# A change to a kernel

A Trainium2 kernel in Tile. Each change is traced through the code before it is run; then its result is given, and at the end why.

## The inputs

From the reference program:

~~~python
D_MODEL = 1024
BATCH = 1
SEQ = 1024
DEPTH = 1
N_HEADS = 16
HEAD_DIM = 64
ATTN_WIDTH = N_HEADS * HEAD_DIM
KV_LATENT = 128
IDX_HEADS = 8
IDX_DIM = 64
TOPK_MAX = 256
Q_BLOCK = 128
RNN_WIDTH = 1024
RNN_BLOCKS = 16
RNN_BLOCK_DIM = RNN_WIDTH // RNN_BLOCKS
CONV_WIDTH = 4
LRU_C = 8.0
NORM_EPS = 1e-6
SPLITS = (ATTN_WIDTH, KV_LATENT, IDX_HEADS * IDX_DIM, IDX_DIM, IDX_HEADS, ATTN_WIDTH, RNN_WIDTH, RNN_WIDTH, 2 * D_MODEL)
IN_WIDTH = sum(SPLITS)
kernel_name = 'hybrid_dsa_rglru_gated_block'
_drawn_inputs = setup_inputs
def setup_inputs(seed: int = 0) -> dict:
    key = jax.random.key(seed)
    ks = jax.random.split(key, 24)
    f32 = jnp.float32
    def nrm(k, shape, scale):
        return jax.random.normal(k, shape, f32) * scale
    u = jax.random.uniform(ks[20], (DEPTH, RNN_WIDTH), f32, minval=0.9, maxval=0.999)
    return {
        'x': jax.random.normal(ks[0], (BATCH, SEQ, D_MODEL), f32),
        'norm_gain': 1.0 + nrm(ks[1], (DEPTH, D_MODEL), 0.01),
        'w_in': nrm(ks[2], (DEPTH, D_MODEL, IN_WIDTH), D_MODEL ** -0.5),
        'b_merge': nrm(ks[3], (DEPTH, 2 * D_MODEL), 0.01),
        'kv_norm_gain': 1.0 + nrm(ks[4], (DEPTH, KV_LATENT), 0.01),
        'w_uk': nrm(ks[5], (DEPTH, N_HEADS, KV_LATENT, HEAD_DIM), KV_LATENT ** -0.5),
        'w_uv': nrm(ks[6], (DEPTH, N_HEADS, KV_LATENT, HEAD_DIM), KV_LATENT ** -0.5),
        'idx_ln_gain': 1.0 + nrm(ks[7], (DEPTH, IDX_DIM), 0.01),
        'idx_ln_bias': nrm(ks[8], (DEPTH, IDX_DIM), 0.01),
        'w_attn_proj': nrm(ks[9], (DEPTH, ATTN_WIDTH, D_MODEL), ATTN_WIDTH ** -0.5),
        'conv_w': nrm(ks[10], (DEPTH, CONV_WIDTH, RNN_WIDTH), CONV_WIDTH ** -0.5),
        'conv_b': nrm(ks[11], (DEPTH, RNN_WIDTH), 0.01),
        'w_rg_a': nrm(ks[12], (DEPTH, RNN_BLOCKS, RNN_BLOCK_DIM, RNN_BLOCK_DIM), RNN_BLOCK_DIM ** -0.5),
        'b_rg_a': nrm(ks[13], (DEPTH, RNN_WIDTH), 0.01),
        'w_rg_x': nrm(ks[14], (DEPTH, RNN_BLOCKS, RNN_BLOCK_DIM, RNN_BLOCK_DIM), RNN_BLOCK_DIM ** -0.5),
        'b_rg_x': nrm(ks[15], (DEPTH, RNN_WIDTH), 0.01),
        'lru_lambda': jnp.log(u) - jnp.log1p(-u),
        'w_rnn_proj': nrm(ks[16], (DEPTH, RNN_WIDTH, D_MODEL), RNN_WIDTH ** -0.5),
        'w_out': nrm(ks[17], (DEPTH, D_MODEL, D_MODEL), D_MODEL ** -0.5),
        'final_norm_gain': 1.0 + nrm(ks[18], (D_MODEL,), 0.01),
    }
def setup_inputs(seed=0):
    import zlib
    import numpy as np
    out = dict(_drawn_inputs(seed))
    spreads = {}
    factors = {'norm_gain': 3.038,
     'b_merge': 25.393,
     'kv_norm_gain': 8.0,
     'idx_ln_gain': 4.535,
     'idx_ln_bias': 6.169,
     'conv_b': 8.0,
     'b_rg_a': 64.0,
     'b_rg_x': 64.0,
     'final_norm_gain': 33.701}
    for name, (base, spread) in spreads.items():
        noise = np.random.default_rng([zlib.crc32(name.encode()), seed]).standard_normal(out[name].shape)
        drawn = base * np.exp(spread * noise) if base else spread * noise
        out[name] = __import__('jax').numpy.asarray(drawn.astype(out[name].dtype))
    for name, factor in factors.items():
        out[name] = (out[name] * factor).astype(out[name].dtype)
    return out
~~~

## The kernel

This version passes the check below. Parts that the changes do not touch are left out, as marked.

~~~python
from contextlib import ExitStack
import concourse.bass as bass
import concourse.tile as tile
from concourse import mybir
from concourse._compat import with_exitstack
from concourse.masks import make_identity
F32 = mybir.dt.float32
F32R = mybir.dt.float32r
BF16 = mybir.dt.bfloat16
I32 = mybir.dt.int32
AF = mybir.ActivationFunctionType
ALU = mybir.AluOpType
AX = mybir.AxisListType
PSUM = bass.MemoryType.PSUM
P = 128
S = 1024
D = 1024
KT = D // P
NB = S // P
HEADS = 16
HD = 64
IH = 8
TOPK = 256
B0 = TOPK // P
EPS = 1e-6
BIG = 2.0 ** 100
NEG = -3.0e38
SLOPES = [2.0 ** (-(h + 1) / 2.0) for h in range(HEADS)]
G_QIDX, G_MA, G_XR, G_GR, G_MR, G_Q, G_GA = 0, 4, 12, 20, 28, 36, 44
V_BM, V_CW, V_CB, V_BA, V_BX, V_LAM, V_KVG, V_LNG, V_LNB, V_N = 0, 16, 48, 56, 64, 72, 80, 81, 82, 83
def off(b):
    return P * b * (b + 1) // 2
def chunks(n, w=512):
    return [(c, min(w, n - c)) for c in range(0, n, w)]
@with_exitstack
def hybrid_kernel(ctx: ExitStack, tc: tile.TileContext, x, w_b, w_a, w_ap, w_rp, w_o, vecs,
                  gain_in, gain_out, w_uk, w_uv, w_rg, out):
    nc = tc.nc
    pool = lambda name, bufs=1, **k: ctx.enter_context(tc.tile_pool(name=name, bufs=bufs, **k))
    base = pool("base")
    wp = pool("wp", 2)
    ps = pool("ps", 2, space=PSUM)
    def zt(name):
        return ps.tile([P, 512], F32, tag="z", name=name, bufs=3)
    def lt(name):
        return ps.tile([P, 512], F32, tag="l", name=name, bufs=2)
    def tt(name):
        return ps.tile([P, 512], F32, tag="t", name=name, bufs=2)
    def ot(name):
        return ps.tile([P, 512], F32, tag="o", name=name, bufs=1)
    ident = base.tile([P, P], F32, name="ident")
    make_identity(nc, ident)
    vec = base.tile([P, V_N], F32, name="vec")
    nc.sync.dma_start(vec, vecs)
    u_r = [tc.dram_tile([P, S], F32, name=f"u_r{c}") for c in range(8)]
    u_a = [tc.dram_tile([P, S], F32, name=f"u_a{c}") for c in range(8)]
    ga_d = [tc.dram_tile([P, S], F32, name=f"ga_d{c}") for c in range(8)]
    mr_d = [tc.dram_tile([P, S], F32, name=f"mr_d{c}") for c in range(8)]
    def split(hi, lo, raw, eng=None):
        nc.scalar.activation(hi, raw, AF.Copy)
        (eng or nc.gpsimd).tensor_tensor(out=lo, in0=raw, in1=hi.bitcast(F32), op=ALU.subtract)
    def load_w(src, name):
        raw = wp.tile([P, 1024], F32, tag="wraw", name=f"wraw_{name}")
        nc.sync.dma_start(raw, src)
        hi = wp.tile([P, 1024], F32R, tag="whi", name=f"whi_{name}")
        lo = wp.tile([P, 1024], F32R, tag="wlo", name=f"wlo_{name}")
        split(hi, lo, raw)
        return hi, lo
    def three(acc, pairs):
        n = len(pairs)
        for k, (ah, al, bh, bl) in enumerate(pairs):
            nc.tensor.matmul(acc, ah, bh, start=(k == 0), stop=False)
            nc.tensor.matmul(acc, ah, bl, start=False, stop=False)
            nc.tensor.matmul(acc, al, bh, start=False, stop=(k == n - 1))
    def proj(w, rhs, name, cols=((0, 512), (512, 512))):
        hi, lo = w
        rh, rl = rhs
        for c0, n in cols:
            acc = zt(f"z_{name}_{c0}")
            three(acc[:, :n], [(hi[:, k * P:(k + 1) * P], lo[:, k * P:(k + 1) * P],
                                rh[:, k, c0:c0 + n], rl[:, k, c0:c0 + n]) for k in range(KT)])
            yield c0, n, acc[:, :n]
    def rsqrt_mean(pl, ss, n, cnt, tag):
        v = pl.tile([P, n], F32, name=f"v_{tag}", tag=f"v_{tag[:2]}")
        y = pl.tile([P, n], F32, name=f"y_{tag}", tag=f"y_{tag[:2]}")
        t = pl.tile([P, n], F32, name=f"t_{tag}", tag=f"t_{tag[:2]}")
        nc.vector.tensor_scalar(v, ss, 1.0 / cnt, EPS, op0=ALU.mult, op1=ALU.add)
        nc.scalar.activation(t, v, AF.Sqrt)
        nc.vector.reciprocal(y, t)
        nc.vector.tensor_tensor(out=t, in0=y, in1=y, op=ALU.mult)
        nc.vector.tensor_tensor(out=t, in0=t, in1=v, op=ALU.mult)
        nc.vector.tensor_scalar(t, t, -0.5, 1.5, op0=ALU.mult, op1=ALU.add)
        nc.vector.tensor_tensor(out=y, in0=y, in1=t, op=ALU.mult)
        return y
    sp8 = base.tile([P, 8], F32, name="sp8")
    nsp8 = base.tile([P, 8], F32, name="nsp8")
    with tc.tile_pool(name="spp", bufs=1) as spp:
        lam = vec[:, V_LAM:V_LAM + 8]
        nl = spp.tile([P, 8], F32, name="nl")
        ab = spp.tile([P, 8], F32, name="ab")
        e = spp.tile([P, 8], F32, name="e")
        z = spp.tile([P, 8], F32, name="z")
        z2 = spp.tile([P, 8], F32, name="z2")
        h = spp.tile([P, 8], F32, name="h")
        nc.vector.tensor_scalar(nl, lam, -1.0, None, op0=ALU.mult)
        nc.vector.tensor_tensor(out=ab, in0=nl, in1=lam, op=ALU.max)
        nc.scalar.activation(e, ab, AF.Exp, scale=-1.0)
# ... lines 108 to 120 left out
    with ExitStack() as p12:
        xnp = p12.enter_context(tc.tile_pool(name="xnp", bufs=1))
        xh = xnp.tile([P, KT, S], F32R, tag="xh", name="xh")
        xl = xnp.tile([P, KT, S], F32R, tag="xl", name="xl")
        cnh = xnp.tile([P, S], F32R, name="cnh")
        cnl = xnp.tile([P, S], F32R, name="cnl")
        sc = xnp.tile([P, off(NB)], F32, tag="sc", name="sc")
        with tc.tile_pool(name="xprep", bufs=3) as xp:
            gin = xp.tile([P, D], F32, name="gin", bufs=1)
            nc.sync.dma_start(gin, gain_in.partition_broadcast(P))
            for i in range(NB):
                xt = xp.tile([P, D], F32, tag="xt", name=f"xt{i}")
                nc.sync.dma_start(xt, x[i * P:(i + 1) * P, :])
                xn = xp.tile([P, D], F32, tag="xn", name=f"xn{i}", bufs=2)
                ss = xp.tile([P, 1], F32, tag="ss", name=f"ss{i}")
# ... lines 136 to 148 left out
        xhl = (xh, xl)
        with ExitStack() as p1:
            ip = p1.enter_context(tc.tile_pool(name="ip", bufs=1))
            kih = ip.tile([P, S], F32R, name="kih")
            kil = ip.tile([P, S], F32R, name="kil")
            wi = ip.tile([P, NB, IH], F32, name="wi")
            T0 = B0 * P
            qi = [ip.tile([P, S - T0], F32R, name=f"qi{j}") for j in range(IH)]
            with tc.tile_pool(name="ap_", bufs=1) as ap:
                araw = ap.tile([P, KT * 200], F32, name="araw")
                nc.sync.dma_start(araw, w_a)
                ah = ap.tile([P, KT, 200], F32R, name="ah")
                al = ap.tile([P, KT, 200], F32R, name="al")
                split(ah.rearrange("p k n -> p (k n)"), al.rearrange("p k n -> p (k n)"), araw)
                za = ap.tile([P, NB, 200], F32, name="za")
# ... lines 164 to 170 left out
                mu = ap.tile([P, NB], F32, name="mu")
                nc.vector.tensor_reduce(mu, kz, axis=AX.X, op=ALU.add)
                nc.vector.tensor_scalar(mu, mu, 1.0 / HD, None, op0=ALU.mult)
                kc = ap.tile([P, NB, HD], F32, name="kc")
                nc.vector.tensor_tensor(out=kc, in0=kz, in1=mu[:, :, None].to_broadcast([P, NB, HD]),
                                        op=ALU.subtract)
                sq = ap.tile([P, NB, P], F32, name="sq")
                nc.scalar.activation(sq[:, :, :HD], kc, AF.Square)
                kss = ap.tile([P, NB], F32, name="kss")
                nc.vector.tensor_reduce(kss, sq[:, :, :HD], axis=AX.X, op=ALU.add)
                kr = rsqrt_mean(ap, kss, NB, HD, "k")
                kd = ap.tile([P, NB, 2, HD], F32, name="kd")
# ... lines 183 to 185 left out
                kf = ap.tile([P, 512], F32, name="kf")
# ... lines 187 to 199 left out
                css = ap.tile([P, NB], F32, name="css")
                nc.vector.tensor_reduce(css, sq, axis=AX.X, op=ALU.add)
                cr = rsqrt_mean(ap, css, NB, P, "c")
                cn = ap.tile([P, NB, P], F32, name="cn")
# ... lines 204 to 214 left out
            rp = p1.enter_context(tc.tile_pool(name="rp", bufs=4))
            for g in range(IH // 2):
# ... lines 217 to 227 left out
                for j in (2 * g, 2 * g + 1):
                    for b in range(B0, NB):
                        L = P * (b + 1)
                        s = sc[:, off(b):off(b) + L]
                        t0 = (b - B0) * P
                        r = rp.tile([P, S], F32, tag="r", name=f"r{b}_{j}")
# ... lines 234 to 244 left out
            for b in range(NB):
                L = P * (b + 1)
# ... lines 247 to 253 left out
        def recurrence(rn, fill):
            rgr = [rn.tile([P, 2, P], F32, name=f"rgr{e}", bufs=1) for e in range(2)]
            for e in range(2):
                nc.gpsimd.memset(rgr[e], 0.0)
            for g in range(4):
                st = []
                for c in (2 * g, 2 * g + 1):
                    T = lambda nm, dt=F32, w=S: rn.tile([P, w], dt, tag=nm, name=f"{nm}{c}")
# ... lines 262 to 266 left out
                    rgh = rn.tile([P, 2, P], F32R, tag="rgh", name=f"rgh{c}")
                    rgl = rn.tile([P, 2, P], F32R, tag="rgl", name=f"rgl{c}")
# ... lines 269 to 279 left out
                    xch = rn.tile([P, S], F32R, tag="xch", name=f"xch{c}", bufs=1)
                    xcl = rn.tile([P, S], F32R, tag="xcl", name=f"xcl{c}", bufs=1)
# ... lines 282 to 300 left out
                for c, r, ig, sg in st:
                    a = rn.tile([P, S], F32, tag="a", name=f"a{c}")
                    sq = rn.tile([P, S], F32, tag="sq", name=f"sq{c}")
# ... lines 304 to 314 left out
        def topk(kp, kp2):
            nb = NB - B0
            SL = lambda b: sc[:, off(b):off(b) + P * (b + 1)]
            junk = kp.tile([P, S], BF16, name="junk")
            cnt = kp.tile([P, nb], F32, name="cnt")
            thr = kp.tile([P, nb], I32, name="thr")
            fail = kp.tile([P, nb], I32, name="fail")
            def count(thr_of, op):
                for b in range(B0, NB):
                    nc.vector.tensor_scalar(junk[:, :P * (b + 1)], SL(b), thr_of(b - B0), None, op0=op,
                                            op1=ALU.add, accum_out=cnt[:, b - B0:b - B0 + 1])
            count(lambda i: 0.0, ALU.is_ge)
            nc.vector.tensor_scalar(fail, cnt, TOPK - 0.5, -1.0, op0=ALU.is_lt, op1=ALU.mult)
            nc.vector.tensor_scalar(thr, fail, 1 << 30, None, op0=ALU.bitwise_xor)
            thf = thr.bitcast(F32)
            for k in range(30, -1, -1):
                count(lambda i: thf[:, i:i + 1], ALU.is_ge)
                nc.vector.tensor_scalar(fail, cnt, TOPK - 0.5, float(2 ** k), op0=ALU.is_lt, op1=ALU.mult)
                if k:
                    nc.vector.scalar_tensor_tensor(thr, fail, 1 << (k - 1), thr, op0=ALU.bitwise_xor,
                                                   op1=ALU.bitwise_xor)
                else:
                    nc.vector.tensor_tensor(out=thr, in0=thr, in1=fail, op=ALU.bitwise_xor)
            count(lambda i: thf[:, i:i + 1], ALU.is_gt)
            need = kp.tile([P, nb], F32, name="need")
            nc.vector.tensor_scalar(need, cnt, -BIG, TOPK * BIG, op0=ALU.mult, op1=ALU.add)
            ones = kp.tile([P, 1], F32, name="ones")
            nc.gpsimd.memset(ones, 1.0)
            for b in range(B0, NB):
                L = P * (b + 1)
                i = b - B0
                s = SL(b)
                th = thf[:, i:i + 1]
                eq = kp2.tile([P, S], F32, tag="eq", name=f"eq{b}")[:, :L]
                pre = kp2.tile([P, S], F32, tag="pre", name=f"pre{b}")[:, :L]
                dist = kp2.tile([P, S], F32, tag="dist", name=f"dist{b}")[:, :L]
                nc.gpsimd.iota(dist, pattern=[[-1, L]], base=b * P, channel_multiplier=1,
                               allow_small_or_imprecise_dtypes=True)
                nc.vector.tensor_scalar(eq, s, th, BIG, op0=ALU.is_equal, op1=ALU.mult)
                nc.vector.tensor_tensor_scan(pre, ones.to_broadcast([P, L]), eq, 0.0, op0=ALU.mult, op1=ALU.add)
                nc.vector.scalar_tensor_tensor(eq, pre, need[:, i:i + 1], eq, op0=ALU.is_gt, op1=ALU.mult)
                nc.vector.tensor_scalar(s, s, th, BIG, op0=ALU.is_lt, op1=ALU.mult)
                nc.vector.tensor_tensor(out=s, in0=s, in1=eq, op=ALU.add)
                nc.gpsimd.tensor_tensor(out=s, in0=s, in1=dist, op=ALU.add)
        with ExitStack() as p3a:
            kp = p3a.enter_context(tc.tile_pool(name="kp", bufs=1))
            grp = p3a.enter_context(tc.tile_pool(name="grp", bufs=3))
            gr = {}
            def merge_r(n):
                g = gr[n] = grp.tile([P, S], F32, tag="gr", name=f"grm{n}")
                w = load_w(w_b[G_MR + n], f"mr{n}")
                for c0, m, acc in proj(w, xhl, f"mr{n}"):
                    nc.scalar.activation(g[:, c0:c0 + m], acc, AF.Sigmoid,
                                         bias=vec[:, V_BM + 8 + n:V_BM + 9 + n])
            def merge_a(n):
                g = grp.tile([P, S], F32, tag="gr", name=f"ga{n}")
                w = load_w(w_b[G_MA + n], f"ma{n}")
                for c0, m, acc in proj(w, xhl, f"ma{n}"):
                    nc.scalar.activation(g[:, c0:c0 + m], acc, AF.Sigmoid, bias=vec[:, V_BM + n:V_BM + n + 1])
                nc.sync.dma_start(ga_d[n], g)
            with tc.tile_pool(name="rn", bufs=2) as rn:
# ... lines 376 to 378 left out
            urp = p3a.enter_context(tc.tile_pool(name="urp", bufs=1))
            kp2 = p3a.enter_context(tc.tile_pool(name="kp2", bufs=1))
            urh = urp.tile([P, KT, S], F32R, name="urh")
            url = urp.tile([P, KT, S], F32R, name="url")
            for c in range(8):
                raw = wp.tile([P, S], F32, tag="wraw", name=f"ur{c}")
                nc.sync.dma_start(raw, u_r[c])
                split(urh[:, c], url[:, c], raw, nc.vector)
# ... lines 387 to 395 left out
        with tc.tile_pool(name="at", bufs=2) as at:
            vts, qts, kss, uks, os_, sgs = {}, {}, {}, {}, {}, {}
            def values(hp):
                ur = at.tile([P, 2, 2, HD], F32, tag="ur", bufs=1, name=f"uraw{hp}")
                nc.sync.dma_start(ur[:, 0], w_uk[:, 2 * hp:2 * hp + 2])
                nc.sync.dma_start(ur[:, 1], w_uv[:, 2 * hp:2 * hp + 2])
                ukh = at.tile([P, 2, 2, HD], F32R, tag="ukh", bufs=1, name=f"ukh{hp}")
                ukl = at.tile([P, 2, 2, HD], F32R, tag="ukl", bufs=1, name=f"ukl{hp}")
                for e in range(2):
                    split(ukh[:, :, e], ukl[:, :, e], ur[:, 0])
                uks[hp] = (ukh, ukl)
                uvh = at.tile([P, P], F32R, tag="uvh", bufs=1, name=f"uvh{hp}")
                uvl = at.tile([P, P], F32R, tag="uvl", bufs=1, name=f"uvl{hp}")
                split(uvh, uvl, ur[:, 1].rearrange("p h d -> p (h d)"))
                vt = [at.tile([P, NB, P], F32R, tag="vt", name=f"vt{hp}_{e}", bufs=4) for e in range(2)]
                for g in range(2):
                    acc = zt(f"v{hp}_{g}")
                    for i in range(4):
                        s0 = (4 * g + i) * P
                        three(acc[:, i * P:(i + 1) * P], [(cnh[:, s0:s0 + P], cnl[:, s0:s0 + P], uvh, uvl)])
                    av = acc.rearrange("p (i n) -> p i n", i=4)
                    for e in range(2):
                        a, b = e * HD, (1 - e) * HD
                        hi = vt[e][:, 4 * g:4 * g + 4, a:a + HD]
                        nc.scalar.activation(hi, av[:, :, e * HD:(e + 1) * HD], AF.Copy)
                        nc.vector.tensor_tensor(out=vt[e][:, 4 * g:4 * g + 4, b:b + HD],
                                                in0=av[:, :, e * HD:(e + 1) * HD], in1=hi.bitcast(F32),
                                                op=ALU.subtract)
                    for e in range(2):
                        vts[2 * hp + e] = vt[e]
            def queries(hp):
                w = load_w(w_b[G_Q + hp], f"q{hp}")
                qt = [at.tile([P, S], F32R, tag="qt", name=f"qt{hp}_{e}", bufs=3) for e in range(2)]
                for c0, n, acc in proj(w, xhl, f"q{hp}"):
                    for e in range(2):
                        a, b = e * HD, (1 - e) * HD
                        qs = -(HD ** -0.5) / SLOPES[2 * hp + e]
                        hi = qt[e][a:a + HD, c0:c0 + n]
                        nc.scalar.activation(hi, acc[a:a + HD], AF.Copy, scale=qs)
                        nc.vector.scalar_tensor_tensor(qt[e][b:b + HD, c0:c0 + n], acc[a:a + HD], qs,
                                                       hi.bitcast(F32), op0=ALU.mult, op1=ALU.subtract)
                for e in range(2):
                    qts[2 * hp + e] = qt[e]
            def keys(h):
                ukh, ukl = uks[h // 2]
                e = h % 2
                kh = at.tile([P, S], F32R, tag="kh", name=f"kh{h}")
                kl = at.tile([P, S], F32R, tag="kl", name=f"kl{h}")
                for c0, n in chunks(S):
                    acc = zt(f"k{h}_{c0}")
                    three(acc, [(ukh[:, e].rearrange("p u d -> p (u d)"),
                                 ukl[:, e].rearrange("p u d -> p (u d)"),
                                 cnh[:, c0:c0 + n], cnl[:, c0:c0 + n])])
                    nc.scalar.activation(kh[:, c0:c0 + n], acc, AF.Copy)
                    nc.vector.tensor_tensor(out=kl[:, c0:c0 + n], in0=acc,
                                            in1=kh[:, c0:c0 + n].bitcast(F32), op=ALU.subtract)
                kss[h] = (kh, kl)
            def gate(hp):
                w = load_w(w_b[G_GA + hp], f"g{hp}")
                sg = sgs[hp] = at.tile([P, S], F32, tag="sg", name=f"sga{hp}", bufs=1)
                for c0, n, acc in proj(w, xhl, f"g{hp}"):
                    nc.scalar.activation(sg[:, c0:c0 + n], acc, AF.Tanh, scale=0.5)
                    nc.vector.scalar_tensor_tensor(sg[:, c0:c0 + n], sg[:, c0:c0 + n], 1.0, acc,
                                                   op0=ALU.add, op1=ALU.mult)
            def gated(hp):
                o, sg = os_[hp], sgs[hp]
                nc.vector.scalar_tensor_tensor(o, o, 0.5, sg, op0=ALU.mult, op1=ALU.mult)
                if hp + 1 < HEADS // 2:
                    nc.sync.dma_start(u_a[hp], o)
            def attend(h):
                hp, e = divmod(h, 2)
                kh, kl = kss[h]
                vt, qt = vts[h], qts[h]
                if e == 0:
                    os_[hp] = at.tile([P, S], F32, tag="o", name=f"o{hp}", bufs=1)
                o = os_[hp]
                for tg in range(NB // 2):
                    pr = []
                    for b in (2 * tg, 2 * tg + 1):
                        L = P * (b + 1)
                        l = at.tile([P, S], F32, tag="l", name=f"l{h}_{b}", bufs=4)
                        m = at.tile([P, 4], F32, tag="m", name=f"m{h}_{b}", bufs=4)
                        mi = None
                        for ci, (c0, n) in enumerate(chunks(L)):
                            acc = lt(f"l{h}_{b}_{c0}")
                            q = qt[:, b * P:(b + 1) * P]
                            nc.tensor.matmul(acc[:, :n], q, kh[:, c0:c0 + n], start=True, stop=False)
                            nc.tensor.matmul(acc[:, :n], q, kl[:, c0:c0 + n], start=False, stop=True)
                            nc.vector.tensor_tensor_reduce(
                                out=l[:, c0:c0 + n], in0=sc[:, off(b) + c0:off(b) + c0 + n],
                                in1=acc[:, :n], scale=SLOPES[h], scalar=3e38 if mi is None else mi,
                                op0=ALU.add, op1=ALU.min, accum_out=m[:, ci:ci + 1])
                            mi = m[:, ci:ci + 1]
                        nc.scalar.activation(l[:, :L], l[:, :L], AF.Exp, scale=-1.0, bias=mi,
                                             accum_out=m[:, 2:3])
                        nc.vector.reciprocal(m[:, 3:4], m[:, 2:3])
                        nc.vector.tensor_scalar(l[:, :L], l[:, :L], m[:, 3:4], None, op0=ALU.mult)
                        pr.append(l)
                    oacc = ot(f"o{h}_{tg}")
                    for jj in range(tg + 1):
                        last = jj == tg
                        tp = tt(f"pT{h}_{tg}_{jj}")
                        blk = [(2 * jj, 0), (2 * jj, 1), (2 * jj + 1, 1)] if last else \
                            [(2 * jj, 0), (2 * jj, 1), (2 * jj + 1, 0), (2 * jj + 1, 1)]
                        for k, (j, u) in enumerate(blk):
                            nc.tensor.transpose(tp[:, k * P:(k + 1) * P], pr[u][:, j * P:(j + 1) * P], ident)
                        n = len(blk) * P
                        ph = at.tile([P, 512], F32R, tag="ph", name=f"ph{h}_{tg}_{jj}", bufs=4)
                        pl = at.tile([P, 512], F32R, tag="pl", name=f"pl{h}_{tg}_{jj}", bufs=4)
                        nc.scalar.activation(ph[:, :n], tp[:, :n], AF.Copy)
                        nc.vector.tensor_tensor(out=pl[:, :n], in0=tp[:, :n], in1=ph[:, :n].bitcast(F32),
                                                op=ALU.subtract)
                        for q_, t_ in ((0, ph), (1, pl)):
                            st = jj == 0 and q_ == 0
                            nc.tensor.matmul(oacc[:, 0:256], vt[:, 2 * jj, :], t_[:, 0:256],
                                             start=st, stop=False)
                            if last:
                                nc.tensor.matmul(oacc[:, 128:256], vt[:, 2 * jj + 1, :],
                                                 t_[:, 256:384], start=False, stop=(q_ == 1))
                            else:
                                nc.tensor.matmul(oacc[:, 0:256], vt[:, 2 * jj + 1, :],
                                                 t_[:, 256:512], start=False, stop=False)
                    a, b = e * HD, (1 - e) * HD
                    tmp = at.tile([P, 256], F32, tag="otmp", name=f"ot{h}_{tg}")
                    nc.scalar.activation(tmp[a:a + HD], oacc[b:b + HD, 0:256], AF.Copy)
                    nc.vector.tensor_tensor(out=o[a:a + HD, tg * 256:(tg + 1) * 256],
                                            in0=oacc[a:a + HD, 0:256], in1=tmp[a:a + HD], op=ALU.add)
            NP2 = HEADS // 2
            ua = {}
            def recall(cs):
                if not ua:
                    ua[0] = xnp.tile([P, KT, S], F32R, tag="xh", name="uah")
                    ua[1] = xnp.tile([P, KT, S], F32R, tag="xl", name="ual")
                for c in cs:
                    if c == NP2 - 1:
                        raw = os_[c]
                    else:
                        raw = wp.tile([P, S], F32, tag="wraw", name=f"ua{c}")
                        nc.sync.dma_start(raw, u_a[c])
                    split(ua[0][:, c], ua[1][:, c], raw, nc.vector if c == NP2 - 1 else nc.gpsimd)
            values(0)
            queries(0)
            keys(0)
            for hp in range(NP2):
                last = hp + 1 == NP2
                if last:
                    gate(hp)
                attend(2 * hp)
                keys(2 * hp + 1)
                if last:
                    recall(range(NP2 - 1))
                attend(2 * hp + 1)
                if not last:
                    gate(hp)
                gated(hp)
                if not last:
                    values(hp + 1)
                    queries(hp + 1)
                    keys(2 * hp + 2)
            recall([NP2 - 1])
        fp = p12.enter_context(tc.tile_pool(name="fp", bufs=1))
        mh = fp.tile([P, KT, S], F32R, name="mh")
        ml = fp.tile([P, KT, S], F32R, name="ml")
        wo = [None, None]
        woh0 = xnp.tile([P, off(NB)], F32R, tag="sc", name="woh0")
        wo[0] = (woh0[:, :KT * 512].rearrange("p (k n) -> p k n", k=KT), fp.tile([P, KT, 512], F32R, name="wol0"))
        def load_wo(hf):
            hi, lo = wo[hf]
            for c in range(0, KT, 2):
                raw = wp.tile([P, 1024], F32, tag="wraw", name=f"wo{hf}_{c}")
                nc.sync.dma_start(raw, w_o[hf, :, c:c + 2].rearrange("p k n -> p (k n)"))
                split(hi[:, c:c + 2].rearrange("p k n -> p (k n)"),
                      lo[:, c:c + 2].rearrange("p k n -> p (k n)"), raw, nc.vector)
        for n in range(8):
            w = load_w(w_ap[n], f"ap{n}")
            g = fp.tile([P, S], F32, tag="gg", name=f"gg{n}")
            r = fp.tile([P, S], F32, tag="mr", name=f"mrl{n}")
            nc.sync.dma_start(g, ga_d[n])
            nc.sync.dma_start(r, mr_d[n])
            for c0, m, acc in proj(w, (ua[0], ua[1]), f"ap{n}"):
                nc.vector.tensor_tensor(out=g[:, c0:c0 + m], in0=g[:, c0:c0 + m], in1=acc, op=ALU.mult)
# ... lines 577 to 579 left out
        wo1 = xnp.tile([P, 2, KT, 512], F32R, tag="xh", name="wo1")
        wo[1] = (wo1[:, 0], wo1[:, 1])
        load_wo(1)
        y = xnp.tile([P, NB, D], F32, tag="xl", name="y")
        gout = fp.tile([P, D], F32, tag="mr", name="gout")
        nc.sync.dma_start(gout, gain_out.partition_broadcast(P))
        for hf in range(2):
            for i in range(NB):
                xt = fp.tile([P, 512], F32, tag="xt2", name=f"x2_{hf}_{i}", bufs=2)
# ... lines 589 to 593 left out
                if hf:
                    sq = fp.tile([P, D], F32, tag="gg", name=f"fsq{i}")
                    ss = fp.tile([P, 1], F32, tag="ss2", name=f"fss{i}", bufs=2)
# ... lines 597 to 599 left out
                    nc.sync.dma_start(out[i * P:(i + 1) * P, :], y[:, i])
def layout(i):
    import numpy as np
    f = {k: np.asarray(v) for k, v in i.items()}
# ... lines 604 to 606 left out
    q, ckv, qidx, kidx, widx, gat, xr, gr, mg = [part(n) for n in range(9)]
    def groups(m, n=P):
        return m.reshape(KT, P, m.shape[1] // n, n).transpose(2, 1, 0, 3)
    def tile_groups(m):
        g = groups(m)
        return g.reshape(g.shape[0], P, KT * P)
    a = {}
    a['x'] = f['x'][0]
    a['w_b'] = np.concatenate([tile_groups(m) for m in (qidx, mg[:, :1024], xr, gr, mg[:, 1024:], q, gat)])
# ... lines 616 to 618 left out
    a['w_o'] = groups(f['w_out'][0], 512)
# ... lines 620 to 632 left out
TC_KW = dict(schedule_with_timeline_sim=True)
OUT_SHAPE = (1024, 1024)
def kernel(**inputs):
# ... lines 636 to 640 left out
    for name, a in layout(inputs).items():
        arrays[f"in_{name}_dram"] = a
        args.append(nc.dram_tensor(f"in_{name}_dram", a.shape, mybir.dt.from_np(a.dtype), kind="ExternalInput").ap())
    o = nc.dram_tensor("out_0_dram", OUT_SHAPE, mybir.dt.from_np(_np.dtype('float32')), kind="ExternalOutput").ap()
# ... lines 645 to 649 left out
~~~

## The check

Each version is built for the chip and then run in the instruction-level simulator with its race detector on. The run must end, and the outputs must be finite and agree with the reference within bounds. A version can fail by a data race, a semaphore race, a deadlock, NaN or inf, wrong values, a read of memory that it has not written, or a refusal by the build. The simulator fills memory that was never written with NaN and refuses most reads of bytes that still belong to an earlier tile. Tile gives a tile its slot at its first write; tiles of one tag take their slots in the order in which the code first writes them, while other ready work may be reordered; a deadlock over slots is found when the kernel is built.

## Change 1, to the kernel above

~~~diff
--- before.py
+++ after.py
@@ -59,27 +59,39 @@
     def split(hi, lo, raw, eng=None):
         nc.scalar.activation(hi, raw, AF.Copy)
         (eng or nc.gpsimd).tensor_tensor(out=lo, in0=raw, in1=hi.bitcast(F32), op=ALU.subtract)
-    def load_w(src, name):
-        raw = wp.tile([P, 1024], F32, tag="wraw", name=f"wraw_{name}")
+    def load_half(src, name):
+        raw = wp.tile([P, 512], F32, tag="wraw", name=f"wraw_{name}")
         nc.sync.dma_start(raw, src)
-        hi = wp.tile([P, 1024], F32R, tag="whi", name=f"whi_{name}")
-        lo = wp.tile([P, 1024], F32R, tag="wlo", name=f"wlo_{name}")
+        hi = wp.tile([P, 512], F32R, tag="whi", name=f"whi_{name}", bufs=4)
+        lo = wp.tile([P, 512], F32R, tag="wlo", name=f"wlo_{name}", bufs=4)
         split(hi, lo, raw)
         return hi, lo
+    def load_w(src, name):
+        return [load_half(src[:, c:c + 512], f"{name}_{c}") for c in (0, 512)]
     def three(acc, pairs):
         n = len(pairs)
         for k, (ah, al, bh, bl) in enumerate(pairs):
             nc.tensor.matmul(acc, ah, bh, start=(k == 0), stop=False)
             nc.tensor.matmul(acc, ah, bl, start=False, stop=False)
             nc.tensor.matmul(acc, al, bh, start=False, stop=(k == n - 1))
-    def proj(w, rhs, name, cols=((0, 512), (512, 512))):
-        hi, lo = w
+    def proj_steps(w, rhs, name, evac, cols=((0, 512), (512, 512)), ks=range(KT)):
         rh, rl = rhs
         for c0, n in cols:
-            acc = zt(f"z_{name}_{c0}")
-            three(acc[:, :n], [(hi[:, k * P:(k + 1) * P], lo[:, k * P:(k + 1) * P],
-                                rh[:, k, c0:c0 + n], rl[:, k, c0:c0 + n]) for k in range(KT)])
-            yield c0, n, acc[:, :n]
+            acc = zt(f"z_{name}_{c0}")[:, :n]
+            for k in ks:
+                wh, wl = (t[:, k % 4 * P:(k % 4 + 1) * P] for t in w[k // 4])
+                xh_, xl_ = rh[:, k, c0:c0 + n], rl[:, k, c0:c0 + n]
+                nc.tensor.matmul(acc, wh, xh_, start=(k == 0), stop=False)
+                nc.tensor.matmul(acc, wh, xl_, start=False, stop=False)
+                nc.tensor.matmul(acc, wl, xh_, start=False, stop=(k == KT - 1))
+                yield 3
+            evac(c0, n, acc)
+    def proj(w, rhs, name, cols=((0, 512), (512, 512))):
+        for c0, n in cols:
+            done = []
+            for _ in proj_steps(w, rhs, name, lambda *a: done.append(a), ((c0, n),)):
+                pass
+            yield done[0]
     def rsqrt_mean(pl, ss, n, cnt, tag):
         v = pl.tile([P, n], F32, name=f"v_{tag}", tag=f"v_{tag[:2]}")
         y = pl.tile([P, n], F32, name=f"y_{tag}", tag=f"y_{tag[:2]}")
@@ -381,9 +393,10 @@
             urh = urp.tile([P, KT, S], F32R, name="urh")
             url = urp.tile([P, KT, S], F32R, name="url")
             for c in range(8):
-                raw = wp.tile([P, S], F32, tag="wraw", name=f"ur{c}")
-                nc.sync.dma_start(raw, u_r[c])
-                split(urh[:, c], url[:, c], raw, nc.vector)
+                for c0 in (0, 512):
+                    raw = wp.tile([P, 512], F32, tag="wraw", name=f"ur{c}_{c0}")
+                    nc.sync.dma_start(raw, u_r[c][:, c0:c0 + 512])
+                    split(urh[:, c, c0:c0 + 512], url[:, c, c0:c0 + 512], raw, nc.vector)
             for n in range(8):
                 g = gr[n]
                 w = load_w(w_rp[n], f"rp{n}")
@@ -393,9 +406,13 @@
                 if n + 3 < 8:
                     merge_r(n + 3)
             topk(kp, kp2)
-        with tc.tile_pool(name="at", bufs=2) as at:
-            vts, qts, kss, uks, os_, sgs = {}, {}, {}, {}, {}, {}
-            def values(hp):
+        NP2 = HEADS // 2
+        uah = {}
+        with ExitStack() as p2:
+            at = p2.enter_context(tc.tile_pool(name="at", bufs=2))
+            p2.enter_context(tc.manual_schedule(engines={mybir.EngineType.PE}))
+            vts, qts, kss, uks, os_, sgs, ws = {}, {}, {}, {}, {}, {}, {}
+            def load_kv(hp):
                 ur = at.tile([P, 2, 2, HD], F32, tag="ur", bufs=1, name=f"uraw{hp}")
                 nc.sync.dma_start(ur[:, 0], w_uk[:, 2 * hp:2 * hp + 2])
                 nc.sync.dma_start(ur[:, 1], w_uv[:, 2 * hp:2 * hp + 2])
@@ -403,16 +420,19 @@
                 ukl = at.tile([P, 2, 2, HD], F32R, tag="ukl", bufs=1, name=f"ukl{hp}")
                 for e in range(2):
                     split(ukh[:, :, e], ukl[:, :, e], ur[:, 0])
-                uks[hp] = (ukh, ukl)
                 uvh = at.tile([P, P], F32R, tag="uvh", bufs=1, name=f"uvh{hp}")
                 uvl = at.tile([P, P], F32R, tag="uvl", bufs=1, name=f"uvl{hp}")
                 split(uvh, uvl, ur[:, 1].rearrange("p h d -> p (h d)"))
+                uks[hp] = (ukh, ukl, uvh, uvl)
+            def values(hp):
+                uvh, uvl = uks[hp][2:]
                 vt = [at.tile([P, NB, P], F32R, tag="vt", name=f"vt{hp}_{e}", bufs=4) for e in range(2)]
                 for g in range(2):
                     acc = zt(f"v{hp}_{g}")
                     for i in range(4):
                         s0 = (4 * g + i) * P
                         three(acc[:, i * P:(i + 1) * P], [(cnh[:, s0:s0 + P], cnl[:, s0:s0 + P], uvh, uvl)])
+                        yield 1.5
                     av = acc.rearrange("p (i n) -> p i n", i=4)
                     for e in range(2):
                         a, b = e * HD, (1 - e) * HD
@@ -421,12 +441,11 @@
                         nc.vector.tensor_tensor(out=vt[e][:, 4 * g:4 * g + 4, b:b + HD],
                                                 in0=av[:, :, e * HD:(e + 1) * HD], in1=hi.bitcast(F32),
                                                 op=ALU.subtract)
-                    for e in range(2):
-                        vts[2 * hp + e] = vt[e]
+                for e in range(2):
+                    vts[2 * hp + e] = vt[e]
             def queries(hp):
-                w = load_w(w_b[G_Q + hp], f"q{hp}")
                 qt = [at.tile([P, S], F32R, tag="qt", name=f"qt{hp}_{e}", bufs=3) for e in range(2)]
-                for c0, n, acc in proj(w, xhl, f"q{hp}"):
+                def evac(c0, n, acc):
                     for e in range(2):
                         a, b = e * HD, (1 - e) * HD
                         qs = -(HD ** -0.5) / SLOPES[2 * hp + e]
@@ -434,10 +453,11 @@
                         nc.scalar.activation(hi, acc[a:a + HD], AF.Copy, scale=qs)
                         nc.vector.scalar_tensor_tensor(qt[e][b:b + HD, c0:c0 + n], acc[a:a + HD], qs,
                                                        hi.bitcast(F32), op0=ALU.mult, op1=ALU.subtract)
+                yield from proj_steps(ws.pop(("q", hp)), xhl, f"q{hp}", evac)
                 for e in range(2):
                     qts[2 * hp + e] = qt[e]
             def keys(h):
-                ukh, ukl = uks[h // 2]
+                ukh, ukl = uks[h // 2][:2]
                 e = h % 2
                 kh = at.tile([P, S], F32R, tag="kh", name=f"kh{h}")
                 kl = at.tile([P, S], F32R, tag="kl", name=f"kl{h}")
@@ -449,34 +469,49 @@
                     nc.scalar.activation(kh[:, c0:c0 + n], acc, AF.Copy)
                     nc.vector.tensor_tensor(out=kl[:, c0:c0 + n], in0=acc,
                                             in1=kh[:, c0:c0 + n].bitcast(F32), op=ALU.subtract)
+                    yield 3
                 kss[h] = (kh, kl)
             def gate(hp):
-                w = load_w(w_b[G_GA + hp], f"g{hp}")
                 sg = sgs[hp] = at.tile([P, S], F32, tag="sg", name=f"sga{hp}", bufs=1)
-                for c0, n, acc in proj(w, xhl, f"g{hp}"):
+                def evac(c0, n, acc):
                     nc.scalar.activation(sg[:, c0:c0 + n], acc, AF.Tanh, scale=0.5)
                     nc.vector.scalar_tensor_tensor(sg[:, c0:c0 + n], sg[:, c0:c0 + n], 1.0, acc,
                                                    op0=ALU.add, op1=ALU.mult)
+                yield from proj_steps(ws.pop(("g", hp)), xhl, f"g{hp}", evac)
+            def recall(cs):
+                if not uah:
+                    uah[0] = xnp.tile([P, KT, S], F32R, tag="xh", name="uah")
+                    uah[1] = xnp.tile([P, KT, S], F32R, tag="xl", name="ual")
+                for c in cs:
+                    for c0 in (0, 512):
+                        if c == NP2 - 1:
+                            raw = os_[c][:, c0:c0 + 512]
+                        else:
+                            raw = wp.tile([P, 512], F32, tag="wraw", name=f"ua{c}_{c0}")
+                            nc.sync.dma_start(raw, u_a[c][:, c0:c0 + 512])
+                        split(uah[0][:, c, c0:c0 + 512], uah[1][:, c, c0:c0 + 512], raw,
+                              nc.vector if c == NP2 - 1 else nc.gpsimd)
             def gated(hp):
                 o, sg = os_[hp], sgs[hp]
                 nc.vector.scalar_tensor_tensor(o, o, 0.5, sg, op0=ALU.mult, op1=ALU.mult)
-                if hp + 1 < HEADS // 2:
+                if hp + 1 < NP2:
                     nc.sync.dma_start(u_a[hp], o)
-            def attend(h):
-                hp, e = divmod(h, 2)
-                kh, kl = kss[h]
-                vt, qt = vts[h], qts[h]
-                if e == 0:
-                    os_[hp] = at.tile([P, S], F32, tag="o", name=f"o{hp}", bufs=1)
-                o = os_[hp]
-                for tg in range(NB // 2):
-                    pr = []
-                    for b in (2 * tg, 2 * tg + 1):
+            prs = {}
+            def logits():
+                for h in range(HEADS):
+                    for b in range(NB):
                         L = P * (b + 1)
-                        l = at.tile([P, S], F32, tag="l", name=f"l{h}_{b}", bufs=4)
-                        m = at.tile([P, 4], F32, tag="m", name=f"m{h}_{b}", bufs=4)
+                        while h not in kss or h not in qts:
+                            yield None
+                        (kh, kl), qt = kss[h], qts[h]
+                        if b < 4:
+                            l = at.tile([P, 512], F32, tag="ls", name=f"l{h}_{b}", bufs=4)
+                        else:
+                            l = at.tile([P, S], F32, tag="lb", name=f"l{h}_{b}", bufs=4)
+                        m = at.tile([P, 4], F32, tag="m", name=f"m{h}_{b}", bufs=8)
                         mi = None
-                        for ci, (c0, n) in enumerate(chunks(L)):
+                        ch = chunks(L)
+                        for ci, (c0, n) in enumerate(ch):
                             acc = lt(f"l{h}_{b}_{c0}")
                             q = qt[:, b * P:(b + 1) * P]
                             nc.tensor.matmul(acc[:, :n], q, kh[:, c0:c0 + n], start=True, stop=False)
@@ -486,72 +521,134 @@
                                 in1=acc[:, :n], scale=SLOPES[h], scalar=3e38 if mi is None else mi,
                                 op0=ALU.add, op1=ALU.min, accum_out=m[:, ci:ci + 1])
                             mi = m[:, ci:ci + 1]
-                        nc.scalar.activation(l[:, :L], l[:, :L], AF.Exp, scale=-1.0, bias=mi,
-                                             accum_out=m[:, 2:3])
-                        nc.vector.reciprocal(m[:, 3:4], m[:, 2:3])
-                        nc.vector.tensor_scalar(l[:, :L], l[:, :L], m[:, 3:4], None, op0=ALU.mult)
-                        pr.append(l)
-                    oacc = ot(f"o{h}_{tg}")
+                            if ci == len(ch) - 1:
+                                nc.scalar.activation(l[:, :L], l[:, :L], AF.Exp, scale=-1.0, bias=mi,
+                                                     accum_out=m[:, 2:3])
+                                nc.vector.reciprocal(m[:, 3:4], m[:, 2:3])
+                                nc.vector.tensor_scalar(l[:, :L], l[:, :L], m[:, 3:4], None, op0=ALU.mult)
+                                prs[h, b] = l
+                            yield 2 * max(n, 256) / 512
+            lg = logits()
+            ahead = [0]
+            def advance(n):
+                while ahead[0] < n:
+                    w = next(lg, 0)
+                    if w is None:
+                        if not fill():
+                            raise RuntimeError("no keys or queries to go on with")
+                        continue
+                    ahead[0] += 1
+                    if w == 0:
+                        return
+                    work(w)
+            items = []
+            state = {"i": 0, "gen": None, "w": 0, "debt": 0.0}
+            weights = []
+            makers = {"v": values, "q": queries, "k": keys, "g": gate}
+            def prefetch(n):
+                while state["w"] < len(weights) and state["w"] < n:
+                    kind, hp = weights[state["w"]]
+                    ws[kind, hp] = load_w(w_b[(G_Q if kind == "q" else G_GA) + hp], f"{kind}{hp}")
+                    state["w"] += 1
+            def fill():
+                while True:
+                    if state["gen"] is None:
+                        if state["i"] == len(items):
+                            return 0
+                        kind, n = items[state["i"]]
+                        state["i"] += 1
+                        if kind in "qg":
+                            prefetch(weights.index((kind, n)) + 2)
+                        if kind == "q":
+                            load_kv(n)
+                        if kind == "u":
+                            recall(range(NP2 - 1))
+                            continue
+                        state["gen"] = makers[kind](n)
+                    w = next(state["gen"], None)
+                    if w is not None:
+                        return w
+                    state["gen"] = None
+            def work(w):
+                state["debt"] += w * RATIO
+                while state["debt"] > 0:
+                    f = fill()
+                    if not f:
+                        state["debt"] = 0.0
+                        return
+                    state["debt"] -= f
+            RATIO = 1.2
+            items += [("q", 0), ("k", 0), ("v", 0)]
+            for hp in range(NP2):
+                items.append(("k", 2 * hp + 1))
+                if hp + 1 < NP2:
+                    items += [("q", hp + 1), ("k", 2 * hp + 2), ("v", hp + 1), ("g", hp)]
+                else:
+                    items += [("g", hp), ("u", 0)]
+            weights += [i for i in items if i[0] in "qg"]
+            LEAD = 7
+            advance(LEAD)
+            chunk = 0.0
+            late = []
+            def outputs(h, tg, jj, vt, ph, pl, oacc):
+                last = jj == tg
+                for q_, t_ in ((0, ph), (1, pl)):
+                    nc.tensor.matmul(oacc[:, 0:256], vt[:, 2 * jj, :], t_[:, 0:256],
+                                     start=(jj == 0 and q_ == 0), stop=False)
+                    if last:
+                        nc.tensor.matmul(oacc[:, 128:256], vt[:, 2 * jj + 1, :],
+                                         t_[:, 256:384], start=False, stop=(q_ == 1))
+                    else:
+                        nc.tensor.matmul(oacc[:, 0:256], vt[:, 2 * jj + 1, :],
+                                         t_[:, 256:512], start=False, stop=False)
+                if last:
+                    hp, e = divmod(h, 2)
+                    if e == 0 and tg == 0:
+                        os_[hp] = at.tile([P, S], F32, tag="o", name=f"o{hp}", bufs=1)
+                    o = os_[hp]
+                    a, b = e * HD, (1 - e) * HD
+                    tmp = at.tile([P, 256], F32, tag="otmp", name=f"ot{h}_{tg}")
+                    nc.scalar.activation(tmp[a:a + HD], oacc[b:b + HD, 0:256], AF.Copy)
+                    nc.vector.tensor_tensor(out=o[a:a + HD, tg * 256:(tg + 1) * 256],
+                                            in0=oacc[a:a + HD, 0:256], in1=tmp[a:a + HD], op=ALU.add)
+                    if e == 1 and tg == NB // 2 - 1:
+                        while hp not in sgs or state["gen"] is not None and items[state["i"] - 1] == ("g", hp):
+                            fill()
+                        gated(hp)
+                work(2.0)
+            for h in range(HEADS):
+                for tg in range(NB // 2):
+                    oacc = None
                     for jj in range(tg + 1):
                         last = jj == tg
+                        chunk += 1.2
+                        advance(LEAD + int(chunk))
+                        while (h, 2 * tg + 1) not in prs or h not in vts:
+                            if (h, 2 * tg + 1) not in prs:
+                                advance(ahead[0] + 1)
+                            else:
+                                fill()
+                        pr = [prs[h, 2 * tg], prs[h, 2 * tg + 1]]
                         tp = tt(f"pT{h}_{tg}_{jj}")
                         blk = [(2 * jj, 0), (2 * jj, 1), (2 * jj + 1, 1)] if last else \
                             [(2 * jj, 0), (2 * jj, 1), (2 * jj + 1, 0), (2 * jj + 1, 1)]
                         for k, (j, u) in enumerate(blk):
                             nc.tensor.transpose(tp[:, k * P:(k + 1) * P], pr[u][:, j * P:(j + 1) * P], ident)
                         n = len(blk) * P
-                        ph = at.tile([P, 512], F32R, tag="ph", name=f"ph{h}_{tg}_{jj}", bufs=4)
-                        pl = at.tile([P, 512], F32R, tag="pl", name=f"pl{h}_{tg}_{jj}", bufs=4)
+                        ph = at.tile([P, 512], F32R, tag="ph", name=f"ph{h}_{tg}_{jj}", bufs=3)
+                        pl = at.tile([P, 512], F32R, tag="pl", name=f"pl{h}_{tg}_{jj}", bufs=3)
                         nc.scalar.activation(ph[:, :n], tp[:, :n], AF.Copy)
                         nc.vector.tensor_tensor(out=pl[:, :n], in0=tp[:, :n], in1=ph[:, :n].bitcast(F32),
                                                 op=ALU.subtract)
-                        for q_, t_ in ((0, ph), (1, pl)):
-                            st = jj == 0 and q_ == 0
-                            nc.tensor.matmul(oacc[:, 0:256], vt[:, 2 * jj, :], t_[:, 0:256],
-                                             start=st, stop=False)
-                            if last:
-                                nc.tensor.matmul(oacc[:, 128:256], vt[:, 2 * jj + 1, :],
-                                                 t_[:, 256:384], start=False, stop=(q_ == 1))
-                            else:
-                                nc.tensor.matmul(oacc[:, 0:256], vt[:, 2 * jj + 1, :],
-                                                 t_[:, 256:512], start=False, stop=False)
-                    a, b = e * HD, (1 - e) * HD
-                    tmp = at.tile([P, 256], F32, tag="otmp", name=f"ot{h}_{tg}")
-                    nc.scalar.activation(tmp[a:a + HD], oacc[b:b + HD, 0:256], AF.Copy)
-                    nc.vector.tensor_tensor(out=o[a:a + HD, tg * 256:(tg + 1) * 256],
-                                            in0=oacc[a:a + HD, 0:256], in1=tmp[a:a + HD], op=ALU.add)
-            NP2 = HEADS // 2
-            ua = {}
-            def recall(cs):
-                if not ua:
-                    ua[0] = xnp.tile([P, KT, S], F32R, tag="xh", name="uah")
-                    ua[1] = xnp.tile([P, KT, S], F32R, tag="xl", name="ual")
-                for c in cs:
-                    if c == NP2 - 1:
-                        raw = os_[c]
-                    else:
-                        raw = wp.tile([P, S], F32, tag="wraw", name=f"ua{c}")
-                        nc.sync.dma_start(raw, u_a[c])
-                    split(ua[0][:, c], ua[1][:, c], raw, nc.vector if c == NP2 - 1 else nc.gpsimd)
-            values(0)
-            queries(0)
-            keys(0)
-            for hp in range(NP2):
-                last = hp + 1 == NP2
-                if last:
-                    gate(hp)
-                attend(2 * hp)
-                keys(2 * hp + 1)
-                if last:
-                    recall(range(NP2 - 1))
-                attend(2 * hp + 1)
-                if not last:
-                    gate(hp)
-                gated(hp)
-                if not last:
-                    values(hp + 1)
-                    queries(hp + 1)
-                    keys(2 * hp + 2)
+                        work(2.0)
+                        if late:
+                            outputs(*late.pop())
+                        if oacc is None:
+                            oacc = ot(f"o{h}_{tg}")
+                        late.append((h, tg, jj, vts[h], ph, pl, oacc))
+            outputs(*late.pop())
+            while fill():
+                pass
             recall([NP2 - 1])
         fp = p12.enter_context(tc.tile_pool(name="fp", bufs=1))
         mh = fp.tile([P, KT, S], F32R, name="mh")
@@ -561,18 +658,17 @@
         wo[0] = (woh0[:, :KT * 512].rearrange("p (k n) -> p k n", k=KT), fp.tile([P, KT, 512], F32R, name="wol0"))
         def load_wo(hf):
             hi, lo = wo[hf]
-            for c in range(0, KT, 2):
-                raw = wp.tile([P, 1024], F32, tag="wraw", name=f"wo{hf}_{c}")
-                nc.sync.dma_start(raw, w_o[hf, :, c:c + 2].rearrange("p k n -> p (k n)"))
-                split(hi[:, c:c + 2].rearrange("p k n -> p (k n)"),
-                      lo[:, c:c + 2].rearrange("p k n -> p (k n)"), raw, nc.vector)
+            for k in range(KT):
+                raw = wp.tile([P, 512], F32, tag="wraw", name=f"wo{hf}_{k}")
+                nc.sync.dma_start(raw, w_o[hf, :, k])
+                split(hi[:, k], lo[:, k], raw, nc.vector)
         for n in range(8):
             w = load_w(w_ap[n], f"ap{n}")
             g = fp.tile([P, S], F32, tag="gg", name=f"gg{n}")
             r = fp.tile([P, S], F32, tag="mr", name=f"mrl{n}")
             nc.sync.dma_start(g, ga_d[n])
             nc.sync.dma_start(r, mr_d[n])
-            for c0, m, acc in proj(w, (ua[0], ua[1]), f"ap{n}"):
+            for c0, m, acc in proj(w, (uah[0], uah[1]), f"ap{n}"):
                 nc.vector.tensor_tensor(out=g[:, c0:c0 + m], in0=g[:, c0:c0 + m], in1=acc, op=ALU.mult)
             nc.vector.tensor_tensor(out=g, in0=g, in1=r, op=ALU.add)
             split(mh[:, n], ml[:, n], g)
~~~

### Trace

1. Hunks in order.
 - `load_half`/`load_w`: 512-wide halves. `wraw` keeps 2 slots, `whi`/`wlo` get 4.
 - `proj_steps`: a generator yielding 3 per k; `proj` wraps it.
 - `urh` loop: 512-wide raws.
 - Attention: `tc.manual_schedule(engines={mybir.EngineType.PE})`. `values`, `queries`, `keys`, `gate` become generators drawn by `fill`. Their tags keep their counts: `vt` 4, `qt` 3, `kh`/`kl` 2, `sg` 1, PSUM `z` 3.
 - `recall` moves into `fill` as item "u".
 - `logits` runs ahead; `l` splits into `ls` and `lb`, 4 slots each; `m` has 8, `ph`/`pl` 3.
 - `outputs` runs one group late.
 - `load_wo`: 512-wide; `ua` becomes `uah`.

2. Weight halves. In `proj_steps`, `w[k // 4]` with columns `k % 4 * P`: k=0 gives half 0, 0:128; k=3 gives half 0, 384:512; k=7 gives half 1, 384:512. This matches the old `k*P` columns. `start=(k == 0)` and `stop=(k == KT - 1)` hold since `ks=range(KT)`. In `proj`, the evac lambda runs after the last yield, so `done[0]` exists when the loop ends. `prefetch(weights.index(...) + 2)` holds two weights, which is four halves, equal to `bufs=4`. Closed.

3. Under the manual schedule PE is taken to follow the emitted order; the context's name and its `engines` argument say so. What matters is where `fill` places work relative to the logits. Does anything hold `fill` back until a slot's earlier tile has been read? `work` does `state["debt"] += w * RATIO` and draws until the debt is gone. `fill` only checks that items remain. No slot limit appears, so the pacing must be counted.

4. Work per head. Logit chunks yield `2 * max(n, 256) / 512`: b0 1, b1 1, b2 1.5, b3 2, b4 2+1, b5 2+1, b6 2+1.5, b7 2+2. That is 19 over 12 chunks. There are 10 groups (1+2+3+4), each with two `work(2.0)`, so 40. Supply is 59 * 1.2 = 70.8 per head, 141.6 per pair.
 Demand per pair: k 6, q 48, k 6, v 12, g 48, total 120. The filler therefore gains about 21.6 units on the logits with every pair.

5. Filler positions, counted from the end of k0. The initial `advance(LEAD)` gets None until q0 and k0 are finished, for free. The same `fill` that finishes k0 goes on to return v0's first 1.5.
 v0 ends at 12, k1 at 18, q1 at 66, k2 at 72, v1 at 84, g0 at 132. Each later pair but the last adds 120. So q(hp+1) spans 18+120hp to 66+120hp, and keys(2hp+2) spans 66+120hp to 72+120hp.

6. Which slots do they need? Order of `qt`: q0_0, q0_1, q1_0 in three slots, then q1_1 needs q0_0, q2_0 needs q0_1, q2_1 needs q1_0, q3_0 needs q1_1, q3_1 needs q2_0. So q(hp+1)_1 needs every logit matmul of head 2hp to have read its `qt`. `kh` with 2 slots: keys(2hp+2) likewise needs head 2hp finished.
 Both column evacuations of `queries` write both e tiles: `hi = qt[e][a:a + HD, c0:c0 + n]`. An accumulator therefore stays occupied until q(hp+1)_1 has its slot.

7. What happens when logits lag? PE fills z with q column 0, z with q column 512, z with keys column 0. All three await evacuation into slots owned by head 2hp. The next z, `k{h}_512`, is the fourth; PE blocks there. If any head-2hp logit matmul is emitted after that point, the cycle is closed. The test is whether head 2hp's last chunk comes before position 69+120hp.

8. First pair, hp=0. Head 0's twelfth chunk needs `LEAD + int(chunk)` >= 12, so group 5. Before it come 4 transposes and 3 late outputs, 14 units, and 17 logit units: 31 * 1.2 = 37.2, plus 1.5 is 38.7. Limit 69. Safe.
 hp=1: head 2 needs 36 chunks, group 25. Before it 24+23 pieces give 94, logits 57-2 = 55: 149 * 1.2 = 178.8, plus 1.5 is 180.3. Limit 189. Safe, with little to spare.

9. hp=2: head 4 needs 60 chunks, 1.2g >= 53, group 45. Before it 44+43 pieces give 174, logits 95-2 = 93: 267 * 1.2 = 320.4, plus 1.5 is 321.9, with overshoot of a few units at most.
 The filler has then passed q3 column 0 (ended 282), q3 column 512 (306), k6 column 0 (309) and k6 column 512 (309 to 312). The fourth z use is emitted about 10 units before head 4's last logit chunk.
 Could `advance(ahead[0] + 1)` pull the logits forward? Group 1 of head h needs chunk 12h+2 and has 12h+8; group 4 needs 12h+8 and has 12h+11; group 7 needs 12h+12 and has 12h+15. That branch does not fire.

10. The cycle, by tiles. `k6_512` in z waits for one of z_q3_0, z_q3_512 or k6_0. The q3 accumulators wait on evacuation into `qt3_1`, which waits for `qt2_0`. That waits for the head 4, b=7 logits matmul, queued on PE behind `k6_512`. The k6_0 accumulator waits for `kh6`, whose slot belongs to `kh4`, read by the same head 4 logits. No third way out exists. Reordering ACT or DVE frees nothing; only PE reordering would, and PE is the engine put under manual order.

11. Do `l` slots or `lt` break it otherwise? No: they can only delay logits further.

12. Remaining places. `sg` with one slot: g(hp) column 0 ends at 108+120hp, while `gated(hp-1)` is emitted near 141.6hp. By hp=6 that is 828 against about 850, so g6 too outruns its slot.
 "u" follows g7 near position 906, which the supply reaches in head 12. `recall(range(NP2 - 1))` then issues reads of `u_a[6]`, but `gated(6)`, its writer, is emitted only after head 13's last output. That is a read of unwritten DRAM in the emitted order, a second fault, met later in the code.

13. `load_wo`: `w_o[hf, :, k]` is [P, 512], matching `raw` and `hi[:, k]`. `uah` is used in the final projections. Closed.

14. Ranking. The slot cycle at q3/k6 against head 4 comes first in the kernel's order, holds on any order of the other engines, and is of the kind found when slots are assigned at build. The early read of `u_a[6]` could be reported instead only if tracing itself objects to a read without a writer, which the printed lines do not show. The forecast is a deadlock, caused by filler that outpaces the logits by about a fifth each pair with nothing to hold it back.

Verdict before the run: it deadlocks (chance of passing: 6 in 100).

### Result

The version deadlocked.

~~~text
DeadlockException: Deadlock detected!
Tile uraw5_7560 (needed by I-7561, InstDMACopy from kernel.py::417) is waiting for a slot of tag 'ur' of pool 'at' (bufs=1); all of that tag's slots are held by uraw4_6951.
Tile ukh4_6954 (needed by I-6956, InstActivation from kernel.py::60) is waiting for a slot of tag 'ukh' of pool 'at' (bufs=1); all of that tag's slots are held by ukh3_6347.
Tile uvh4_6960 (needed by I-6962, InstActivation from kernel.py::60) is waiting for a slot of tag 'uvh' of pool 'at' (bufs=1); all of that tag's slots are held by uvh3_6353.
Tile qt3_1_6358 (needed by I-6470, InstActivation from kernel.py::453) is waiting for a slot of tag 'qt' of pool 'at' (bufs=3); all of that tag's slots are held by qt2_0_5753, qt2_1_5754, qt3_0_6357.
Tile kh6_6578 (needed by I-6584, InstActivation from kernel.py::469) is waiting for a slot of tag 'kh' of pool 'at' (bufs=2); all of that tag's slots are held by kh4_5962, kh5_6296.
Tile whi_g3_0_6941 (needed by I-6943, InstActivation from kernel.py::60) is waiting for a slot of tag 'whi' of pool 'wp' (bufs=4); all of that tag's slots are held by whi_g2_0_6334, whi_g2_512_6340, whi_q4_0_6680, whi_q4_512_6686.
Tile k6_512_6594 (needed by I-6595, InstMatmult from kernel.py::74) is waiting for a slot of tag 'z' of pool 'ps' (bufs=3); all of that tag's slots are held by k6_0_6580, z_q3_0_6359, z_q3_512_6472.
Tile wraw_q5_0_7290 (needed by I-7291, InstDMACopy from kernel.py::64) is waiting for a slot of tag 'wraw' of pool 'wp' (bufs=2); all of that tag's slots are held by wraw_g3_0_6939, wraw_g3_512_6945.
If the tiles on a line above must be live at the same time, raise bufs= for their tag or give some of them another tag.
  line 741, in kernel: with tile.TileContext(nc, **TC_KW) as tc:
~~~

## Trying a fix

Step 10 found it: `k6_512` waits in tag `z` behind `z_q3_0`, `z_q3_512` and `k6_0`, whose evacuations need slots held by `qt2_0` and `kh4`, while head 4's logits stand later on PE. A repair can make `fill` stop at slots still owed; this can serve for step 12's faults too.

~~~diff
--- before.py
+++ after.py
@@ -543,5 +543,5 @@
                     work(w)
             items = []
-            state = {"i": 0, "gen": None, "w": 0, "debt": 0.0}
+            state = {"i": 0, "gen": None, "w": 0, "debt": 0.0, "pairs": 0}
             weights = []
             makers = {"v": values, "q": queries, "k": keys, "g": gate}
@@ -551,4 +551,14 @@
                     ws[kind, hp] = load_w(w_b[(G_Q if kind == "q" else G_GA) + hp], f"{kind}{hp}")
                     state["w"] += 1
+            def ready(kind, n):
+                if kind == "q":
+                    return ahead[0] >= 12 * (2 * n - 1)
+                if kind == "k":
+                    return ahead[0] >= 12 * (n - 1)
+                if kind == "v":
+                    return state["pairs"] >= n - 1
+                if kind == "g":
+                    return state["pairs"] >= n
+                return state["pairs"] >= NP2 - 1
             def fill():
                 while True:
@@ -557,4 +567,6 @@
                             return 0
                         kind, n = items[state["i"]]
+                        if not ready(kind, n):
+                            return 0
                         state["i"] += 1
                         if kind in "qg":
@@ -616,4 +628,5 @@
                             fill()
                         gated(hp)
+                        state["pairs"] = hp + 1
                 work(2.0)
             for h in range(HEADS):
~~~

Each item now starts only once the logits or outputs that free its `qt`, `kh`, `vt` or `sg` slots are emitted, and `u` follows `gated(6)`. At every forced `fill` the count suffices: a head's keys are demanded only when its predecessor is complete, so neither the RuntimeError nor an endless wait arises. Remaining risks are a tight SBUF total, near 205 KiB by the printed tiles, and faults of the PE order that the deadlock hid. Chance of passing: 77 in 100.

The patched version passed the check.

The run confirms that the version with the `ready` tests builds and agrees with the reference; the patched version was not run on a chip. None of the five tests is proven alone. The patch cures the fault and keeps the change, but gives up some overlap: a blocked `fill` drops its debt. A place to mend is `if not fill()`, which would raise even after an item had just finished.

## Why change 1 failed

The code and the message give the rule: an instruction on an engine of fixed order must not wait, through a chain of slots, on a later instruction of that engine. The first kernel had the same counts for `z`, `qt` and `kh`, but called `queries(hp + 1)` and `keys(2 * hp + 2)` after `attend(2 * hp + 1)`, so the readers always came first.

On a chip. The build stops while the instructions are being ordered, so no program exists and nothing reaches a chip.

The trace in hindsight. The forecast was right. Steps 7, 9 and 10 decided it and hold. Step 12's "about 850" leaves out the chunks of lead and the first 1.5 of v0; with them it is about 865. The step's conclusion stands. Step 3 took PE's fixed order from the context's name, a guess; the message agrees with it.

Step 12's second fault, `u_a[6]` read before `gated(6)`, was never run alone. The patched version lacks it: `state["pairs"] >= n` holds g7, and so the "u" behind it, until `gated(6)` is emitted. The same test covers the `sg` slot.

To carry over. When a change interleaves projection work with its consumers by a paced generator on an engine of fixed order, sum supply against demand per round and find the first round where that engine must wait, through the slots, on a reader that it issues later; two safe rounds prove nothing when the surplus accumulates.
